# A change to a kernel

A Trainium2 kernel in raw Bass. Each change is traced through the code before it is run; then its result is given, and at the end why.

## The inputs

From the reference program:

~~~python
D_MODEL = 1024
BATCH = 1
SEQ = 512
DEPTH = 2
HEAD_DIM = 64
N_HEADS = D_MODEL // HEAD_DIM
N_KV_HEADS = 4
GRID_W = 64
NA_ROWS_MAX = 8
NA_COLS = 16
WINDOW = 128
BLOCK = 128
N_BUCKETS = 32
MAX_EXACT = 8
MAX_DISTANCE = 128
D_FF = 4 * D_MODEL
N_MIXERS = 2
N_A_LAYERS = (DEPTH + 1) // 2
N_B_LAYERS = DEPTH // 2
EPS = 1e-6
kernel_name = "hybrid_natten_swa_sqrelu_encoder"
_drawn_inputs = setup_inputs
def setup_inputs(seed: int = 0) -> dict:
    key = jax.random.key(seed)
    ks = jax.random.split(key, 14)
    f32 = jnp.float32
    D = D_MODEL
    kvd = N_KV_HEADS * HEAD_DIM
    res_scale = (2 * DEPTH) ** -0.5
    return {
        "x": jax.random.normal(ks[0], (BATCH, SEQ, D), f32),
        "mix_norm": 1.0 + 0.01 * jax.random.normal(ks[1], (DEPTH, D), f32),
        "mlp_norm": 1.0 + 0.01 * jax.random.normal(ks[2], (DEPTH, D), f32),
        "final_norm": 1.0 + 0.01 * jax.random.normal(ks[3], (D,), f32),
        "na_w_qkv": jax.random.normal(ks[4], (N_A_LAYERS, D, 3 * D), f32) * D ** -0.5,
        "na_rpb": 0.1 * jax.random.normal(ks[5], (N_A_LAYERS, N_HEADS, 2 * NA_ROWS_MAX - 1, 2 * NA_COLS - 1), f32),
        "na_w_o": jax.random.normal(ks[6], (N_A_LAYERS, D, D), f32) * D ** -0.5 * res_scale,
        "swa_w_qkv": jax.random.normal(ks[7], (N_B_LAYERS, D, D + 2 * kvd), f32) * D ** -0.5,
        "swa_sinks": 0.5 * jax.random.normal(ks[8], (N_B_LAYERS, N_HEADS), f32),
        "swa_w_o": jax.random.normal(ks[9], (N_B_LAYERS, D, D), f32) * D ** -0.5 * res_scale,
        "t5_rel_table": 0.1 * jax.random.normal(ks[10], (N_BUCKETS, N_HEADS), f32),
        "mlp_w_in": jax.random.normal(ks[11], (DEPTH, D, D_FF), f32) * D ** -0.5,
        "mlp_w_out": jax.random.normal(ks[12], (DEPTH, D_FF, D), f32) * D_FF ** -0.5 * res_scale,
    }
def setup_inputs(seed=0):
    import zlib
    import numpy as np
    out = dict(_drawn_inputs(seed))
    spreads = {}
    factors = {'mix_norm': 8.0,
     'mlp_norm': 6.749,
     'final_norm': 36.432,
     'na_rpb': 7.66,
     'swa_sinks': 8.0,
     't5_rel_table': 33.43}
    for name, (base, spread) in spreads.items():
        noise = np.random.default_rng([zlib.crc32(name.encode()), seed]).standard_normal(out[name].shape)
        drawn = base * np.exp(spread * noise) if base else spread * noise
        out[name] = __import__('jax').numpy.asarray(drawn.astype(out[name].dtype))
    for name, factor in factors.items():
        out[name] = (out[name] * factor).astype(out[name].dtype)
    return out
~~~

## The kernel

This version passes the check below. Parts that the changes do not touch are left out, as marked.

~~~python
import numpy as np
from contextlib import ExitStack
import concourse.bass as bass
from concourse import mybir
F32 = mybir.dt.float32
F32R = mybir.dt.float32r
ALU = mybir.AluOpType
ACT = mybir.ActivationFunctionType
P = 128
D, SEQ, FF = 1024, 512, 4096
HD, HEADS, KV = 64, 16, 4
TURN = 32
ROWS, COLS = 8, 64
NA_COLS = 16
KT = D // P
# ... lines 16 to 21 left out
QC = COLS // QT
# ... lines 23 to 36 left out
UNIT = 6 * P
CH_NA, CH_NAO, CH_MLP0 = 0, 24, 32
CH_SW, CH_SWO, CH_MLP1 = 64, 76, 84
# ... lines 40 to 42 left out
QUARTERS, GROUPS, PAIRS_K = 4, 4, 4
IN_STAGES = [range(0, 9), range(9, 17), range(17, 25), range(25, 32)]
FEW = SEQ // 2
QUAD = PAIRS_K * P
# ... lines 47 to 50 left out
def in_tile(n):
    quarter, at = divmod(n, 8)
    return 8 * quarter + at // 2 + 4 * (at % 2)
def in_place(m, n):
    tile = in_tile(n)
    return IN_MLP[m] + 32 * (tile // 16) + tile % 16
# ... lines 57 to 73 stand in the diff
       for m in range(2) for q in range(QUARTERS) for i, (g, r) in enumerate(run_order(m, q))}
EARLY = 4
EARLY_BLOCKS = ([(g, k) for g in (0, 1) for k in range(4)]
# ... lines 77 to 79 left out
LAST_OUT = 24
SW_PRODUCTS = (15, 17, 22, 23, 24, 0, 5, 10, 13, 15)
SW_EARLY = [[], [], [], [], [0, 1], [2], [3], [4], [5], [6], [7], [], [8, 9], [10, 11], [12], [13]]
# ... lines 83 to 90 stand in the diff
    def __init__(self, a, b=0, i=None):
        self.a, self.b, self.i = a, b, i
    def __add__(self, n):
        return At(self.a + n, self.b, self.i)
    def __mul__(self, n):
        return At(self.a * n, self.b * n, self.i)
    @property
    def v(self):
        return self.a if self.i is None or self.b == 0 else self.i * self.b + self.a
    @property
    def half(self):
        return At(self.a // 2, self.b // 2, self.i)
    @property
    def odd(self):
        return self.a % 2
def encoder(nc, xT, wstream, gains, rpb, sinks, rel_table, na_mask, onehot, out):
# ... lines 107 to 109 left out
    with ExitStack() as ctx:
        def sb(name, shape, dt=F32):
            return ctx.enter_context(nc.sbuf_tensor(name, shape, dt))
        def sem(name):
            return ctx.enter_context(nc.semaphore(name))
# ... lines 115 to 119 left out
        room = sb("room", [P, 12 * SEQ])
# ... lines 121 to 136 left out
        scaled = room[:, 8 * SEQ:10 * SEQ].rearrange("p (n s) -> p n s", n=2)
        o_raw, o_tok = (room[:, at * FEW:(at + 1) * FEW].rearrange("p (h j d) -> p h j d", h=2, j=2) for at in (20, 21))
        bias_flat = d_raw[:].rearrange("p a b -> p (a b)")
        bias_m = bias_flat.rearrange("p (g i c r) -> p g i c r", g=2, i=QT, c=WC)
        rpb_pad = bias_flat[0:HEADS, 0:RPB_R * PITCH].rearrange("h (r u) -> h r u", u=PITCH)
        rpb_in = bias_flat[0:HEADS, RPB_R * PITCH:RPB_R * (PITCH + RPB_C)].rearrange("h (r u) -> h r u", u=RPB_C)
        w_sums = room[:, 0:4 * SEQ]
# ... lines 144 to 150 stand in the diff
        rstd = sb("rstd", [P, SEQ])
        first_std = sb("first_std", [P, QT])
        ident, ones = sb("ident", [P, P]), sb("ones", [P, P])
        mask = sb("mask", [P, QT, WC])
        gain = sb("gain", [P, NORMS * KT])
# ... lines 156 to 162 left out
        last_std, pick = sb("last_std", [P, 2, 2]), sb("pick", [P, 3])
        sw_sink, sw_nsink = sb("sw_sink", [P, 2, 2]), sb("sw_nsink", [P, 2, 2])
        acc = [ctx.enter_context(nc.psum_tensor(f"acc{n}", [P, SEQ], F32)) for n in range(2)]
        s_ps = ctx.enter_context(nc.psum_tensor("s_ps", [P, 2, 512], F32))
        pt_ps = ctx.enter_context(nc.psum_tensor("pt_ps", [P, 8, P], F32))
# ... lines 168 to 175 left out
        y_stored, sinks_placed, rpb_reversed = sem("y_stored"), sem("sinks_placed"), sem("rpb_reversed")
# ... lines 177 to 182 left out
        d_hi_made, d_split = sem("d_hi_made"), sem("d_split")
        hidden_summed, u_hi_made, u_split = sem("hidden_summed"), sem("u_hi_made"), sem("u_split")
        run_done, run_taken, first_added = sem("run_done"), sem("run_taken"), sem("first_added")
# ... lines 186 to 188 left out
        x_prepared, h_split, sq_cleared = sem("x_prepared"), sem("h_split"), sem("sq_cleared")
# ... lines 190 to 192 left out
        stat_done, std_made, rstd_made = sem("stat_done"), sem("std_made"), sem("rstd_made")
# ... lines 194 to 205 left out
        y_made = sem("y_made")
        last_rstd_done = sem("last_rstd_done")
        x_gained = sem("x_gained")
        half_tokens = [slice(0, SEQ // 2), slice(SEQ // 2, SEQ)]
        last_stats = [acc[n][:, 0:2] for n in range(2)]
        last_rstd = [acc[n][:, FEW:SEQ] for n in range(2)]
# ... lines 212 to 225 left out
        def flat(t):
            return t.rearrange("p a b -> p (a b)")
# ... lines 228 to 243 left out
        def sw_probs(n, hh):
            blocks = SW_BLOCKS[n][1]
            at = (n % 2) * UNIT + blocks * P * hh
# ... lines 247 to 278 left out
            return (w_raw if g % 2 else d_raw)
        def run_bank(gi, r):
# ... lines 281 to 287 stand in the diff
                return flat(om_ps[:, n, 0:2, :])
            return flat(pt_ps[:, 4 * n:4 * n + 2, :])
        def square_at(k):
            return room[:, (4, 4, 5, 8, 9, 10, 11, 4)[k] * SEQ:(5, 5, 6, 9, 10, 11, 12, 5)[k] * SEQ]
        def x_quarter(g, i, j):
            return x[:, 2 * g + i, half_tokens[j]]
        block = ctx.enter_context(nc.Block())
        @block.sync
        def _(sp):
            def load_weights(c, place=None):
                if c.a >= 2 or c.b:
                    sp.wait_ge(w_split, (c + -1).v)
                sp.dma_start(w_raw[:, c.odd, :], wstream[c.v if place is None else place]).then_inc(w_landed[c.odd], 16)
            def turn_inverse(p):
                sp.wait_ge(inv_turned, p + 2)
                if p >= 1:
                    sp.wait_ge(o_scaled, p)
                for q in range(P // TURN):
                    sp.dma_start(rden_dram[:, TURN * q:TURN * (q + 1)], sw_turned[TURN * q:TURN * q + HEADS // 2, :]).then_inc(rden_stored, 16)
                sp.wait_ge(rden_stored, (p + 1) * (16 * (P // TURN)))
# ... lines 308 to 312 left out
            for k in range(2):
                sp.dma_start(x[:, k, :], xT[k]).then_inc(x_landed[k], 16)
            sp.dma_start(rpb_in[:], rpb).then_inc(rpb_landed, 16)
            load_weights(At(1))
            for k in range(2, KT):
                sp.dma_start(x[:, k, :], xT[k]).then_inc(x_landed[k], 16)
            def load_behind_group(c, place, gi):
                sp.wait_ge(d_split, 4 * gi + 4)
                sp.dma_start(w_raw[:, c % 2, :], wstream[place]).then_inc(w_landed[c % 2], 16)
            def load_group(m, q, g):
                gi = 16 * m + 4 * q + g
                if gi >= 2:
                    sp.wait_ge(d_split, 4 * gi - 4)
                if (q, g) == (0, 0):
                    sp.wait_ge(logits_made, UNITS_NA)
                    sp.wait_ge(o_split, HEADS + 2 * PAIRS * m)
                ahead = IN_STAGES[q][-2:]
                for i in range(2) if g != 1 or ahead[0] % 2 == 0 else (1, 0):
                    if g == 1:
                        sp.wait_ge(w_split, (CH_MLP0, CH_MLP1)[m] + ahead[ahead[0] % 2 != i] + 1)
                    sp.dma_start(raw_rows(q, g)[:, i, :], wstream[out_place(m, q, 2 * g + i)]).then_inc(d_landed[g % 2][i], 16)
# ... lines 334 to 357 left out
            for n in range(6, 8):
                load_weights(At(CH_SW + n), CH_SW + SW_SHIFT + n)
            for m in range(1, PAIRS + 1):
                if m > 1:
                    turn_inverse(m - 2)
                load_weights(At(m + CH_SW + 7), m + CH_SW + SW_SHIFT + 7)
            turn_inverse(PAIRS - 1)
# ... lines 365 to 376 stand in the diff
            nc.gpsimd.memset(ident[:], 0.0).then_inc(pool_filled, 1)
            pool.wait_ge(pool_filled, 2)
# ... lines 379 to 404 left out
            def split_weights(c):
                pool.wait_ge(w_hi_made, c + 1)
                pool.wait_ge(w_split, c)
                nc.gpsimd.tensor_tensor(w_lo[:, c % 2, :], w_raw[:, c % 2, :], f32(w_hi[:, c % 2, :]),
                                        ALU.subtract).then_inc(w_split, 1)
            def load_t5_bias(pair):
                heads = bass.ds((pair * 2).v, 2)
                for a in range(P // QC):
                    at = P - QC - QC * a
# ... lines 414 to 476 left out
        def _(pe):
# ... lines 478 to 485 left out
            def part(c, g, tile, ks, k0=0, first=True, last=True, taken=False, bank=None, weights=None):
                hi, lo = weights or (w_hi[:, c.odd, :], w_lo[:, c.odd, :])
                bank = acc[g.odd][:] if bank is None else bank
# ... lines 489 to 509 left out
            def early_part(ch, gr, heads_before, start, stop):
                heads = 0
                for n in range(start, stop):
# ... lines 513 to 522 left out
                    bank = acc[g][:] if g < 2 else s_ps[:, g - 2, :]
# ... lines 524 to 640 left out
            def output_projection(ch, gr, heads_before, start, with_table):
                early_part(ch, gr, heads_before, start, LAST_OUT)
                if with_table:
                    pe.wait_ge(table_landed, 16 * 2)
                    outputs_read(At(UNITS_NA))
                    nc.tensor.matmul(flat(misc_ps[:])[0:HEADS, 0:RELS], table[:], onehot_sb[:], start=True,
                                     stop=True).then_inc(t5_product, 1)
                early_part(ch, gr, heads_before, LAST_OUT, len(EARLY_BLOCKS))
                for n in range(2):
                    pe.wait_ge(acc_taken, gr + n + 1)
# ... lines 651 to 669 stand in the diff
                for b in range(2):
                    ins = nc.tensor.transpose(last_rstd[n][:, b * P:(b + 1) * P], last_std[:, n, b:b + 1].to_broadcast([P, P]), ident[:])
                ins.then_inc(last_rstd_done, 1)
            def run(m, q, g, r, ks=range(PAIRS_K)):
                gi, quarter = 16 * m + 4 * q + g, 4 * m + q
                before = {2: 1, 7: 6, 4: 7, 3: 5}
                resumed = r in before and not apart(m, q, g, r)
                if ks[0] == 0:
                    pe.wait_ge(d_split, 4 * gi + WEIGHTS_PIECE[r])
# ... lines 679 to 687 stand in the diff
                for k in ks:
                    if g == 0:
                        pe.wait_ge(u_split, 3 * (4 * quarter + k) + HIDDEN_PIECE[r])
                    b = slice((own * PAIRS_K + k) * P, (own * PAIRS_K + k + 1) * P)
                    parts = w_parts[:, weights_half(q, g), :, b]
                    ins = product(run_bank(gi, r), (parts[:, 0, :], parts[:, 1, :]), (uh[:, k, other, :], ul[:, k, other, :]),
                                  k == 0 and not resumed, k == PAIRS_K - 1, resumed)
                if ks[-1] == PAIRS_K - 1:
                    ins.then_inc(run_done, 1)
            def mlp(m, norm):
                c0 = (CH_MLP0, CH_MLP1)[m]
                for q, stage in enumerate(IN_STAGES):
                    for n in stage:
                        c = At(c0 + n)
                        if n == 0:
                            part_after_norm(c, c, norm)
                        else:
# ... lines 705 to 719 stand in the diff
                for k in range(6):
                    pe.wait_ge(h_low, KT * n + k + 1)
# ... lines 722 to 756 left out
            def sw_values(p, g):
                pe.wait_ge(pt_split, (sw_unit(p, 2 * g + 1) + 1).v)
                pe.wait_ge(o_summed, (p + HEADS).v)
                dst = flat(sw_bank(g)).rearrange("p (h u q) -> p h u q", h=2, u=2)
# ... lines 761 to 847 left out
        def _(act):
            def split_weights(c):
                if c.a >= 2:
                    act.wait_ge(w_used, (c + -1).v)
                act.wait_ge(w_landed[c.odd], ((c.half + 1) * 16).v)
                nc.scalar.copy(w_hi[:, c.odd, :], w_raw[:, c.odd, :]).then_inc(w_hi_made, 1)
# ... lines 854 to 863 left out
            def gain_of(n, k):
                at = k + KT * n
# ... lines 866 to 886 left out
            def tile_high(g, e, dst, order=None):
                act.wait_ge(acc_taken, (g + 1).v)
                src = scaled[:, e.odd, :]
                if order is not None:
                    dst, src = order[0](dst), order[1](src)
# ... lines 892 to 966 left out
            def output_projection(ch, gr, norm):
                split_weights(At(ch + EARLY))
                for k in range(KT):
                    prepare_x(norm, At(k), lambda: act.wait_ge(acc_taken, gr + k + 1))
                    if k in SPLIT_AFTER:
                        split_weights(At(ch + SPLIT_AFTER[k]))
# ... lines 973 to 996 stand in the diff
                nc.scalar.copy(chunk_parts(0, half)[:, c % 2, :], w_raw[:, c % 2, :]).then_inc(w_hi_made, 1)
            def group_high(m, q, g, piece):
                gi, quarter, raw = 16 * m + 4 * q + g, 4 * m + q, raw_rows(q, g)
                c0 = (CH_MLP0, CH_MLP1)[m]
                if g >= 2:
                    act.wait_ge(run_done, RUN[quarter, g - 2, {1: 1, 2: 5, 3: 4, 4: 3}[piece]])
                elif g == 0 and q:
                    act.wait_ge(run_done, RUNS * quarter)
                elif g == 1 and piece > 2:
                    stage = IN_STAGES[q]
                    last = [max(n for n in stage if (c0 + n) % 2 == odd) for odd in range(2)]
                    act.wait_ge(w_used, c0 + last[piece == 3] + 1)
                elif g == 1 and q:
                    act.wait_ge(run_done, RUN[quarter - 1, 3, 2])
# ... lines 1011 to 1023 left out
            def prepare_tile(m, k):
                n = 2 * m + 2
                act.wait_ge(run_taken, RUN[4 * m + 3, k // 2, 4 if k == KT - 1 else 3])
                if m == 0:
                    nc.scalar.activation(h_hi[:, k, :], x[:, k, :], ACT.Copy, scale=gain[:, KT * n + k:KT * n + k + 1])
                if k == KT - 1:
                    act.wait_ge(h_split, KT * n + 2)
                nc.scalar.activation(square_at(k) if k else sqsum[:], x[:, k, :], ACT.Square).then_inc(x_prepared, 1)
            def square(m, n):
                c = (CH_MLP0, CH_MLP1)[m] + n
                at = hidden[:, n % 4, :]
                act.wait_ge(acc_taken, c + 1)
                nc.scalar.activation(at, at, ACT.Square).then_inc(squared, 1)
            def hidden_high(m, n):
# ... lines 1038 to 1042 left out
                nc.scalar.copy(uh[:, k, 0, :], first[:, 0:FEW]).then_inc(u_hi_made, 1)
# ... lines 1044 to 1046 left out
            def mlp(m, norm):
                c0 = (CH_MLP0, CH_MLP1)[m]
                deviation(norm)
                for q, stage in enumerate(IN_STAGES):
                    ends = q == QUARTERS - 1
# ... lines 1052 to 1067 left out
                    for g in range(GROUPS):
                        if g < GROUPS - 1:
                            for piece in range(3 if ends and g == 0 else 1, 5):
                                group_high(m, q, g + 1, piece)
                        elif not ends:
                            square(m, 8 * q + 8)
                            for n in IN_STAGES[q + 1][0:2]:
                                chunk_high(c0 + n, (q + 1) % 2, run_done, RUN[4 * m + q, 2, 3 if n % 2 == 0 else 4])
# ... lines 1076 to 1082 stand in the diff
                                    gained(k)
                if m == 1:
                    last_norm()
# ... lines 1086 to 1104 left out
            def sw_pt_high(p, n):
                act.wait_ge(pt_done, (sw_unit(p, n) + 1).v)
                nc.scalar.copy(sw_pt_part(0, n), pt_ps[:, 0:2 * SW_BLOCKS[n][1], :]).then_inc(pt_hi_made, 1)
# ... lines 1108 to 1146 left out
            for k in range(KT):
                act.wait_ge(x_landed[k], 16)
                nc.scalar.activation(h_hi[:, k, :], x[:, k, :], ACT.Copy, scale=gain[:, k:k + 1]).then_inc(first_hi, 1)
                if k >= 3:
                    act.wait_ge(h_split, k - 2)
                nc.scalar.activation(first_square(k), x[:, k, :], ACT.Square).then_inc(x_prepared, 1)
# ... lines 1153 to 1158 left out
                    na_step(At(2 + n, 2, i))
            na_step(At(8), dense=False)
            na_o_shift(At(7), 1)
# ... lines 1162 to 1169 stand in the diff
            split_weights(At(CH_SW + 4))
            v_high(At(UNITS_NA), v_hi[:, 0:4, :, :])
            split_weights(At(CH_SW + 5))
            keys_high(1)
            nc.scalar.activation(one[:, 0:1], ones[:, 0:1], ACT.Exp)
            split_weights(At(CH_SW + 6))
# ... lines 1176 to 1191 left out
        def _(dve):
            def split_weights(c):
                dve.wait_ge(w_hi_made, (c + 1).v)
                nc.vector.tensor_tensor(w_lo[:, c.odd, :], w_raw[:, c.odd, :], f32(w_hi[:, c.odd, :]),
                                        ALU.subtract).then_inc(w_split, 1)
            def clear_squares(n):
                nc.vector.memset(sqsum[:], 0.0).then_inc(sq_cleared, 1)
            def finish_x(n, k):
                tile = k + KT * n
                dve.wait_ge(x_prepared, (tile + 1).v)
                if n < NORMS - 1:
                    nc.vector.scalar_tensor_tensor(out=h_lo[:, k.v, :], in0=x[:, k.v, :],
                                                   scalar=gain[:, bass.ds(tile.v, 1)], in1=f32(h_hi[:, k.v, :]),
                                                   op0=ALU.mult, op1=ALU.subtract).then_inc(h_low, 1)
                dve.wait_ge(sq_cleared, CLEARED[n])
                if tile.a >= 1:
                    dve.wait_ge(h_split, tile.v)
                nc.vector.tensor_tensor(sqsum[:], sqsum[:], probs[:, SEQ * k.odd:SEQ * (k.odd + 1)],
                                        ALU.add).then_inc(h_split, 1)
            def reciprocal_deviation(n):
                dve.wait_ge(std_made, n + 1)
                nc.vector.reciprocal(rstd[:], rstd[:]).then_inc(rstd_made, 1)
                dve.wait_ge(rstd_made, n + 1)
            def scale(c, g, dst, factor, op=ALU.mult, order=lambda t: t, bank=None):
                bank = acc[g.odd][:] if bank is None else bank
# ... lines 1217 to 1327 left out
            def add_to_x(c, g, k):
                dve.wait_ge(w_used, (c + 1).v)
                nc.vector.tensor_tensor(x[:, k.v, :], acc[g.odd][:], x[:, k.v, :], ALU.add).then_inc(acc_taken, 1)
            def add_early(ch, done_before, k):
# ... lines 1332 to 1335 left out
                bank = acc[k][:] if k < 2 else s_ps[:, k - 2, :]
                nc.vector.tensor_tensor(x[:, k, :], bank, x[:, k, :], ALU.add).then_inc(acc_taken, 1)
            def output_projection(ch, gr, norm):
                def add(k):
# ... lines 1340 to 1344 left out
                add(0)
                for k in range(KT):
                    if k < EARLY - 1:
                        add(k + 1)
                    elif k >= EARLY:
                        add(k)
# ... lines 1351 to 1374 stand in the diff
                                        ALU.subtract).then_inc(w_split, 1)
            def weight_sum(m, q, g, n):
                gi, raw = 16 * m + 4 * q + g, raw_rows(q, g)
                s1, s2, s3, s4 = (w_sums[:, k * QUAD:(k + 1) * QUAD] for k in range(4))
                a11, a12, a21, a22 = (raw[:, k // 2, k % 2 * QUAD:(k % 2 + 1) * QUAD] for k in range(4))
                if n == 1:
                    dve.wait_ge(logits_made, UNITS_NA + 4 * PAIRS * m)
                    if gi:
                        dve.wait_ge(d_split, 4 * gi - 2)
                    dve.wait_ge(d_landed[g % 2][1], 16 * (gi // 2 + 1))
                    nc.vector.tensor_tensor(s1, a21, a22, ALU.add).then_inc(sums_made, 1)
                elif n == 3:
                    if gi:
                        dve.wait_ge(d_split, 4 * gi)
                    dve.wait_ge(d_landed[g % 2][0], 16 * (gi // 2 + 1))
                    nc.vector.tensor_tensor(s3, a11, a21, ALU.subtract).then_inc(sums_made, 1)
                elif n == 2:
                    dve.wait_ge(sums_made, 4 * gi + 1)
                    nc.vector.tensor_tensor(s2, s1, a11, ALU.subtract).then_inc(sums_made, 1)
                else:
                    dve.wait_ge(sums_made, 4 * gi + 3)
                    nc.vector.tensor_tensor(s4, a12, s2, ALU.subtract).then_inc(sums_made, 1)
            def group_low(m, q, g, piece):
                gi, raw = 16 * m + 4 * q + g, raw_rows(q, g)
                dve.wait_ge(d_hi_made, 4 * gi + piece)
                if piece == 1:
                    at, end, src = 4, 5, raw[:, 0, 0:QUAD]
                elif piece == 2:
                    at, end, src = 5, 7, w_sums[:, 0:2 * QUAD]
                elif piece == 3:
                    at, end, src = 2, 4, raw[:, :, QUAD:2 * QUAD]
                else:
                    at, end, src = 0, 2, w_sums[:, 2 * QUAD:4 * QUAD]
# ... lines 1408 to 1410 left out
                nc.vector.tensor_tensor(low, src, f32(high), ALU.subtract).then_inc(d_split, 1)
            def add_first_run(m, g, n):
                once = first_run[:, g, :]
                if n == 0:
                    dve.wait_ge(run_taken, RUN[4 * m + 3, g, 1])
                    at = x[:, 2 * g + 1, :].rearrange("p (j t) -> p j t", j=2)
                    nc.vector.tensor_tensor(at, at, once[:, None, :].to_broadcast([P, 2, FEW]), ALU.add).then_inc(first_added, 1)
                else:
                    dve.wait_ge(run_taken, RUN[4 * m + 3, g, 6])
                    nc.vector.tensor_tensor(x_quarter(g, 0, 1), x_quarter(g, 0, 1), once, ALU.add).then_inc(first_added, 1)
            def add_square(m, k):
                tile = KT * (2 * m + 2) + k
                dve.wait_ge(x_prepared, tile + 1)
                if k > 1:
                    dve.wait_ge(h_split, tile)
                nc.vector.tensor_tensor(sqsum[:], sqsum[:], square_at(k), ALU.add).then_inc(h_split, 2 if k == 1 else 1)
            def take_run(m, q, g, r):
                gi, quarter = 16 * m + 4 * q + g, 4 * m + q
                dve.wait_ge(run_done, RUN[quarter, g, r])
                bank = run_bank(gi, r)
                if r == 1:
                    dst = first_run[:, g, :]
                    if q == 0:
                        nc.vector.tensor_copy(dst, bank).then_inc(run_taken, 1)
                        return
                    dve.wait_ge(run_taken, RUN[quarter - 1, g, 1])
                    if q == QUARTERS - 1 and g == 0:
                        nc.vector.tensor_tensor(dst, bank, dst, ALU.add)
                        dst = x_quarter(0, 0, 0)
                        dve.wait_ge(run_taken, RUN[quarter - 1, 0, 2])
                else:
                    i, j = {2: (0, 0), 6: (0, 1), 3: (0, 1), 4: (1, 0), 5: (1, 1), 7: (1, 1)}[r]
                    dst = x_quarter(g, i, j)
                    if q == QUARTERS - 1 and r in (4, 5, 7):
                        dve.wait_ge(first_added, 2 * (4 * m + g) + 1)
                    if q == QUARTERS - 1 and r == 3:
                        dve.wait_ge(first_added, 2 * (4 * m + g) + 2)
                    same = {2: (2,), 4: (4,), 6: (6, 3), 3: (6, 3), 5: (5, 7), 7: (5, 7)}[r]
                    if apart(m, q, g, r):
                        same = (6, 3, 5) if g else (2, 1)
# ... lines 1451 to 1456 stand in the diff
                    dve.wait_ge(first_added, 2 * (4 * m + g) + 2)
                    ins = nc.vector.tensor_tensor(other, bank, other, ALU.add)
                ins.then_inc(run_taken, 1)
            def take_hidden(m, n):
# ... lines 1461 to 1464 left out
                nc.vector.scalar_tensor_tensor(out=hidden[:, n % 4, :], in0=acc[c % 2][:], scalar=0.0, in1=rstd[:],
                                               op0=ALU.max, op1=ALU.mult).then_inc(acc_taken, 1)
            def hidden_sums(m, n):
                pair = 16 * m + n // 2
                at = n % 4 - 1
# ... lines 1470 to 1476 left out
                nc.vector.tensor_tensor(t_sums[:, 1, :], second[:, FEW:SEQ], t_sums[:, 0, :], ALU.subtract).then_inc(hidden_summed, 1)
                dve.wait_ge(hidden_summed, 3 * pair + 2)
                nc.vector.tensor_tensor(t_sums[:, 3, :], second[:, 0:FEW], t_sums[:, 1, :], ALU.subtract).then_inc(hidden_summed, 1)
            def hidden_low(m, n):
# ... lines 1481 to 1483 left out
                nc.vector.tensor_tensor(ul[:, k, 0, :], first[:, 0:FEW], f32(uh[:, k, 0, :]), ALU.subtract).then_inc(u_split, 1)
# ... lines 1485 to 1489 left out
            def finish_h(n, k):
                tile = KT * n + k
                dve.wait_ge(x_prepared, tile + 1)
                nc.vector.scalar_tensor_tensor(out=h_lo[:, k, :], in0=x[:, k, :], scalar=gain[:, tile:tile + 1],
                                               in1=f32(h_hi[:, k, :]), op0=ALU.mult, op1=ALU.subtract).then_inc(h_low, 1)
# ... lines 1495 to 1515 stand in the diff
                    finish_h(2, {3: 0, 5: 1, 7: 2, 8: 3}[slot])
            def mlp(m, norm):
                c0 = (CH_MLP0, CH_MLP1)[m]
                reciprocal_deviation(norm)
                for q, stage in enumerate(IN_STAGES):
                    ends = q == QUARTERS - 1
                    for n in stage:
                        if n == 8 * q + 8:
                            continue
                        take_hidden(m, n)
                        if n == 0:
# ... lines 1527 to 1532 stand in the diff
                        elif n == 8 * q + 2:
                            for k in (1, 3, 2, 4):
                                weight_sum(m, q, 0, k)
                            group_low(m, q, 0, 1)
                        elif n == 8 * q + 4:
                            for piece in range(2, 5):
                                group_low(m, q, 0, piece)
                        elif n == 8 * q + 6 and ends:
                            for k in (1, 3, 2, 4):
# ... lines 1542 to 1555 stand in the diff
                            if slot == 0:
                                take_hidden(m, 8 * q + 8)
                            elif slot in (3, 5):
                                chunk_low(c0 + IN_STAGES[q + 1][slot // 4], (q + 1) % 2)
                        elif m == 0 and slot in (4, 6):
# ... lines 1561 to 1572 stand in the diff
                        add_square(0, k)
                    for k in (6, 7):
                        finish_h(2, k)
                    for k in range(4, KT):
                        add_square(0, k)
            def token_reciprocal(n, count):
                dve.wait_ge(std_made, n + 1)
                nc.vector.reciprocal(first_std[:], first_std[:]).then_inc(rstd_made, 1)
                dve.wait_ge(first_rstd_made, count)
            def sw_logits(p, n):
# ... lines 1583 to 1590 left out
                at = (kb - n + 1) * P
# ... lines 1592 to 1597 left out
            def sw_inverse(p):
# ... lines 1599 to 1601 left out
                nc.vector.tensor_tensor(dens, flat(rsum[:, slots, :]), flat(esink[:]), ALU.add).then_inc(den_made, 1)
                dve.wait_ge(den_made, (made + 1).v)
                dve.wait_ge(inv_turned, (p + 1).v)
                nc.vector.reciprocal(sw_inv[:, 0:HEADS // 2], dens).then_inc(den_made, 1)
# ... lines 1606 to 1681 left out
            nc.vector.tensor_copy(idle_b[:].rearrange("p (a b) -> p a b", a=QT),
                                  ones[:, None, :].to_broadcast([P, QT, P])).then_inc(idle_made, 1)
# ... lines 1684 to 1705 left out
            nc.vector.tensor_scalar(nsink[:], sink[:], -1.0, None, ALU.mult).then_inc(nsink_made, 1)
            nc.vector.memset(t5_row, LOWEST).then_inc(t5_cleared, 1)
            dve.wait_ge(t5_cleared, 1)
            dve.wait_ge(t5_product, 1)
            nc.vector.tensor_copy(t5_row[:, P - 1:P - 1 + RELS], flat(misc_ps[:])[0:HEADS, 0:RELS]).then_inc(t5_made, 1)
            clear_squares(1)
# ... lines 1712 to 1720 stand in the diff
            queries_low(At(0))
            scale(At(CH_SW + 2), At(GR_SW + 2), vT[:, :], 1.0)
            split_weights(At(CH_SW + 4))
            v_low(At(UNITS_NA), v_hi[:, 0:4, :, :], v_lo[:, 0:4, :, :])
            scale_tile(At(CH_SW + 3), At(GR_SW + 3), At(TI_SW + 2), 1.0)
            split_weights(At(CH_SW + 5))
# ... lines 1727 to 1817 left out
~~~

## The check

Each version is built for the chip and then run in the instruction-level simulator with its race detector on. The run must end, and the outputs must be finite and agree with the reference within bounds. A version can fail by a data race, a semaphore race, a deadlock, NaN or inf, wrong values, a read of memory that it has not written, or a refusal by the build. The simulator fills memory that was never written with NaN and refuses most reads of bytes that still belong to an earlier tile.

## Change 1, to the kernel above

~~~diff
--- before.py
+++ after.py
@@ -57,17 +57,19 @@
 def out_place(m, q, tile):
     return IN_MLP[m] + 32 * (q // 2) + 16 + 2 * tile + q % 2
 def run_order(m, q):
-    order = [(0, 1), (0, 6), (0, 5), (0, 2), (0, 7)]
-    if q == QUARTERS - 1:
-        order = [(0, 1), (0, 2), (0, 6), (0, 5), (0, 7)]
+    ends = q == QUARTERS - 1
+    order = [(0, 6), (0, 1), (0, 2), (0, 5), (0, 4), (0, 7)] if ends else [(0, 1), (0, 6), (0, 5), (0, 2), (0, 7)]
     for g in range(1, GROUPS):
-        order += [(g, 1), (g, 6), (g - 1, 4), (g - 1, 3), (g, 5), (g, 7), (g, 2)]
+        order += [(g, 1), (g, 6)] + [(0, 4)] * (g == 1 and not ends) + [(g - 1, 4)] * (g > 1) + [(g - 1, 3), (g, 5), (g, 7), (g, 2)]
     order += [(3, 3), (3, 4)]
     if (m, q) == (1, 3):
-        order[-9:] = [(3, 1), (3, 6), (2, 4), (3, 2), (3, 7), (2, 3), (3, 4), (3, 5), (3, 3)]
+        order[-9:] = [(3, 1), (3, 6), (2, 4), (3, 7), (3, 2), (3, 4), (2, 3), (3, 5), (3, 3)]
     return order
 def apart(m, q, g, r):
-    return (q, g, r) == (3, 0, 2) or (m, q, g, r) == (1, 3, 3, 3)
+    return (q, g) == (3, 0) and r in (2, 4) or (m, q, g, r) == (1, 3, 3, 3)
+HALF_SQUARES = [(4, 0), (5, 1), (5, 0), (6, 0), (7, 0), (4, 1), (7, 1), (6, 1)]
+HALF_ADDS = [(4, 0), (5, 1), (5, 0), (6, 0), (4, 1), (7, 1)]
+LAST_TILE = (7, 6)
 CLEARED = {0: 1, 1: 2, 3: 3}
 RUNS = 7 * GROUPS
 RUN = {(4 * m + q, g, r): RUNS * (4 * m + q) + i + 1
@@ -83,8 +85,7 @@
 NA_EARLY = [(0, 8), (8, 14), (14, 20)]
 SPLIT_AFTER = {0: 5, 2: 6, 4: 7, 6: 8, 7: 9}
 UNITS_NA = 2 * PAIRS
-FIRST_STORES = [(0, 2), (2, 4), (4, 6), (6, 8)]
-LAST_STORES = [(0, 1), (1, 2), (2, 4), (4, 6), (6, 8)]
+STORES = [(0, 2), (2, 4), (4, 6), (6, 8)]
 TI_NA, TI_SW = 0, 16
 NORMS = 5
 class At:
@@ -144,7 +145,7 @@
         t_sums = room[:, 4 * SEQ:6 * SEQ].rearrange("p (n s) -> p n s", n=4)
         first_run = room[:, 6 * SEQ:8 * SEQ].rearrange("p (g s) -> p g s", g=GROUPS)
         hidden = room[:, 8 * SEQ:12 * SEQ].rearrange("p (n s) -> p n s", n=4)
-        last_square = room[:, 0:2 * SEQ].rearrange("p (n s) -> p n s", n=2)
+        half_squares = room[:, 0:4 * SEQ].rearrange("p (n s) -> p n s", n=8)
         uh, ul = (t[:].rearrange("p a b -> p (a b)").rearrange("p (k n s) -> p k n s", k=PAIRS_K, n=7) for t in (u_hi, u_lo))
         onehot_sb = sb("onehot_sb", [32, RELS])
         sqsum = sb("sqsum", [P, SEQ])
@@ -281,7 +282,7 @@
             m, q, g = gi // 16, gi // 4 % 4, gi % 4
             n = gi % 2
             if apart(m, q, g, r):
-                return s_ps[:, 1 - n, 0:FEW]
+                return flat(pt_ps[:, 4 - 4 * n:6 - 4 * n, :]) if r == 4 else s_ps[:, 1 - n, 0:FEW]
             if r in (1, 2):
                 return s_ps[:, n, 0:FEW]
             if r in (5, 3):
@@ -365,12 +366,12 @@
             for c in range(CH_SWO + 4, CH_MLP1):
                 load_weights(At(c), c + SW_SHIFT)
             load_mlp(1)
-            for n, stores in enumerate((FIRST_STORES, LAST_STORES)):
-                for k, end in stores:
+            for n in range(2):
+                for k, end in STORES:
                     sp.wait_ge(y_made, KT * n + end)
                     sp.dma_start(out[k:end, :, half_tokens[n]].rearrange("k p t -> p k t"),
                                  x[:, k:end, half_tokens[n]]).then_inc(y_stored, 16)
-            sp.wait_ge(y_stored, 16 * (len(FIRST_STORES) + len(LAST_STORES)))
+            sp.wait_ge(y_stored, 16 * 2 * len(STORES))
         @block.gpsimd
         def _(pool):
             nc.gpsimd.memset(rpb_pad[:], 0.0).then_inc(pool_filled, 1)
@@ -651,19 +652,17 @@
                     part(At(ch + EARLY + n), At(gr + EARLY + n), u_tile, ALL, taken=True)
                 for n in range(2, 4):
                     part(At(ch + EARLY + n), At(gr + EARLY + n), u_tile, ALL)
-            def first_statistic_of_last():
-                pe.wait_ge(h_split, KT * NORMS - 2)
+            def last_statistics(n):
+                alone = (LAST_TILE[n], n)
                 pe.wait_ge(pool_filled, 4)
-                for n in range(2):
-                    for b in range(2):
-                        nc.tensor.matmul(last_stats[n], sqsum[:, (2 * n + b) * P:(2 * n + b + 1) * P],
-                                         pick[:, 1 - b:3 - b], start=b == 0, stop=False)
-            def last_statistics(n):
-                pe.wait_ge(x_prepared, KT * NORMS + 2 * n)
-                for k in range(2):
-                    for b in range(2):
-                        ins = nc.tensor.matmul(last_stats[n], last_square[:, k, (2 * n + b) * P:(2 * n + b + 1) * P],
-                                               pick[:, 1 - b:3 - b], start=False, stop=k == 1 and b == 1)
+                pe.wait_ge(h_split, KT * (NORMS - 1) + 4 + len([a for a in HALF_ADDS if n or not a[1]]))
+                for b in range(2):
+                    nc.tensor.matmul(last_stats[n], sqsum[:, (2 * n + b) * P:(2 * n + b + 1) * P],
+                                     pick[:, 1 - b:3 - b], start=b == 0, stop=False)
+                pe.wait_ge(x_prepared, KT * (NORMS - 1) + 4 + HALF_SQUARES.index(alone) + 1)
+                for b in range(2):
+                    ins = nc.tensor.matmul(last_stats[n], half_squares[:, HALF_SQUARES.index(alone), b * P:(b + 1) * P],
+                                           pick[:, 1 - b:3 - b], start=False, stop=b == 1)
                 ins.then_inc(stat_done, 1)
             def spread_rstd(n):
                 pe.wait_ge(rstd_made, NORMS + n)
@@ -679,9 +678,11 @@
                     if resumed:
                         pe.wait_ge(run_taken, RUN[quarter, g, before[r]])
                     elif apart(m, q, g, r):
-                        pe.wait_ge(run_taken, RUN[quarter, g - 1, 2] if g else RUN[quarter - 1, GROUPS - 1, 2])
-                    elif q == QUARTERS - 1 and (g, r) == (1, 1):
-                        pe.wait_ge(run_taken, RUN[quarter, 0, 2])
+                        pe.wait_ge(run_taken, RUN[quarter, g - 1, 2] if g else RUN[quarter - 1, GROUPS - 1, r])
+                    elif q == QUARTERS - 1 and g == 1 and r != 5:
+                        pe.wait_ge(run_taken, RUN[quarter, 0, {1: 2, 6: 4}[r]])
+                    elif q == QUARTERS - 1 and (g, r) == (2, 6):
+                        pe.wait_ge(run_taken, RUN[quarter, 0, 7])
                     elif gi >= 2:
                         pe.wait_ge(run_taken, RUN[(gi - 2) // 4, (gi - 2) % 4, {1: 2, 6: 4, 5: 3}[r]])
                 own, other = OWN_WEIGHTS[r], OWN_HIDDEN[r]
@@ -705,15 +706,15 @@
                             part(c, c, h_tile, ALL, weights=(chunk_parts(0, q % 2)[:, c.odd, :], chunk_parts(1, q % 2)[:, c.odd, :]))
                     ends = q == QUARTERS - 1
                     if ends:
-                        for r in (1, 6, 5, 2):
+                        for r in (6, 1, 2, 5, 4):
                             run(m, q, 0, r, range(PAIRS_K - 1))
                     for i, (g, r) in enumerate(run_order(m, q)):
-                        if (m, q, g, r) == (1, 3, 3, 3):
-                            first_statistic_of_last()
+                        run(m, q, g, r, range(PAIRS_K - 1 if ends and i < 5 else 0, PAIRS_K))
+                        if (m, q, g, r) == (1, 3, 2, 3):
                             last_statistics(0)
-                        run(m, q, g, r, range(PAIRS_K - 1 if ends and i < 4 else 0, PAIRS_K))
+                        elif (m, q, g, r) == (1, 3, 3, 5):
+                            spread_rstd(0)
                 if m == 1:
-                    spread_rstd(0)
                     last_statistics(1)
                     spread_rstd(1)
             def two_after_norm(c, g, n):
@@ -973,24 +974,34 @@
                 load_sqrt()
             def gained(k, t=slice(0, SEQ)):
                 nc.scalar.activation(x[:, k, t], x[:, k, t], ACT.Copy, scale=gain[:, 4 * KT + k:4 * KT + k + 1]).then_inc(x_gained, 1)
-            def last_half_square(i, n, r):
-                act.wait_ge(run_taken, RUN[7, 3, r])
-                nc.scalar.activation(last_square[:, i, half_tokens[n]], x[:, KT - 2 + i, half_tokens[n]], ACT.Square).then_inc(x_prepared, 1)
+            def last_half_square(k, n, r, quarter=7):
+                act.wait_ge(run_taken, RUN[quarter, k // 2, r])
+                nc.scalar.activation(half_squares[:, HALF_SQUARES.index((k, n)), :], x[:, k, half_tokens[n]],
+                                     ACT.Square).then_inc(x_prepared, 1)
             def last_deviation(n):
                 act.wait_ge(stat_done, NORMS + n)
                 nc.scalar.activation(last_std[:, n, :], last_stats[n], ACT.Sqrt, bias=eps[:], scale=1.0 / D).then_inc(std_made, 1)
             def last_norm():
+                act.wait_ge(d_split, 4 * 2 * 16)
+                last_half_square(4, 0, 2)
+                gained(4, half_tokens[0])
+                last_half_square(5, 1, 7)
+                gained(5, half_tokens[1])
                 load_sqrt()
-                last_half_square(0, 0, 2)
-                last_half_square(1, 0, 4)
-                last_half_square(1, 1, 5)
+                last_half_square(5, 0, 4)
+                gained(5, half_tokens[0])
+                last_half_square(6, 0, 2)
+                gained(6, half_tokens[0])
+                last_half_square(7, 0, 4)
+                gained(7, half_tokens[0])
+                last_half_square(4, 1, 3)
                 last_deviation(0)
-                last_half_square(0, 1, 3)
-                for i in range(2):
-                    gained(KT - 2 + i, half_tokens[0])
+                gained(4, half_tokens[1])
+                last_half_square(7, 1, 5)
+                gained(7, half_tokens[1])
+                last_half_square(6, 1, 3)
+                gained(6, half_tokens[1])
                 last_deviation(1)
-                for i in range(2):
-                    gained(KT - 2 + i, half_tokens[1])
             def chunk_high(c, half, free, count):
                 act.wait_ge(free, count)
                 act.wait_ge(w_landed[c % 2], (c // 2 + 1) * 16)
@@ -1076,7 +1087,7 @@
                         elif m == 0:
                             for n in range(2):
                                 chunk_high(CH_SW + n, 0, run_done, RUN[4 * m + q, 2, 4 if n else 3])
-                        if ends and g:
+                        if ends and g and not (m == 1 and g == GROUPS - 1):
                             for k in (2 * g - 2, 2 * g - 1):
                                 prepare_tile(m, k)
                                 if m == 1:
@@ -1162,8 +1173,8 @@
             na_o_high(At(7), 1)
             output_projection(CH_NAO, GR_NAO, 1)
             mlp(0, 1)
+            split_weights(At(CH_SW + 2))
             token_deviation(2, 2)
-            split_weights(At(CH_SW + 2))
             keys_high(0)
             split_weights(At(CH_SW + 3))
             queries_high(At(0))
@@ -1351,24 +1362,42 @@
                     finish_x(norm, At(k))
                     if k in SPLIT_AFTER:
                         split_weights(At(ch + SPLIT_AFTER[k]))
-            def last_norm():
-                def reciprocal(n):
-                    dve.wait_ge(std_made, NORMS + n)
-                    nc.vector.reciprocal(last_std[:, n, :], last_std[:, n, :]).then_inc(rstd_made, 1)
-                def result(n, k, end):
-                    t = half_tokens[n]
-                    spread = last_rstd[n].rearrange("p (o t) -> p o t", o=1).to_broadcast([P, 2, FEW])
-                    dve.wait_ge(last_rstd_done, n + 1)
-                    dve.wait_ge(x_gained, KT - 2 + 2 * n + (2 if end == KT else 0))
-                    nc.vector.tensor_tensor(x[:, k:end, t], x[:, k:end, t], spread[:, 0:end - k, :], ALU.mult).then_inc(y_made, end - k)
-                reciprocal(0)
-                for k, end in FIRST_STORES[0:2]:
-                    result(0, k, end)
-                reciprocal(1)
-                for k, end in FIRST_STORES[2:]:
-                    result(0, k, end)
-                for k, end in LAST_STORES:
-                    result(1, k, end)
+            def last_reciprocal(n):
+                dve.wait_ge(std_made, NORMS + n)
+                nc.vector.reciprocal(last_std[:, n, :], last_std[:, n, :]).then_inc(rstd_made, 1)
+            def add_half(k, n):
+                at = HALF_ADDS.index((k, n))
+                square = HALF_SQUARES.index((k, n))
+                dve.wait_ge(x_prepared, KT * (NORMS - 1) + 4 + square + 1)
+                dve.wait_ge(h_split, KT * (NORMS - 1) + 4 + at)
+                nc.vector.tensor_tensor(sqsum[:, half_tokens[n]], sqsum[:, half_tokens[n]], half_squares[:, square, :],
+                                        ALU.add).then_inc(h_split, 1)
+            def result(n, i):
+                (k, end), t = STORES[i], half_tokens[n]
+                spread = last_rstd[n].rearrange("p (o t) -> p o t", o=1).to_broadcast([P, 2, FEW])
+                dve.wait_ge(last_rstd_done, n + 1)
+                dve.wait_ge(x_gained, max(4 + HALF_SQUARES.index((j, n)) + 1 if j >= 4 else j + 1 for j in range(k, end)))
+                nc.vector.tensor_tensor(x[:, k:end, t], x[:, k:end, t], spread, ALU.mult).then_inc(y_made, end - k)
+            def last_norm(slot):
+                if slot < 3:
+                    add_square(1, slot + 1)
+                if slot == 2:
+                    add_half(4, 0)
+                elif slot in (3, 4, 5):
+                    add_half(*HALF_ADDS[slot - 2])
+                elif slot == 6:
+                    last_reciprocal(0)
+                elif slot == 7:
+                    add_half(4, 1)
+                    result(0, 0)
+                    add_half(7, 1)
+                elif slot == 8:
+                    result(0, 1)
+                    result(0, 2)
+                    last_reciprocal(1)
+                    result(0, 3)
+                    for i in range(4):
+                        result(1, i)
             def chunk_low(c, half):
                 dve.wait_ge(w_hi_made, c + 1)
                 nc.vector.tensor_tensor(chunk_parts(1, half)[:, c % 2, :], w_raw[:, c % 2, :], f32(chunk_parts(0, half)[:, c % 2, :]),
@@ -1451,6 +1480,10 @@
                     earlier = [RUN[k, g, s] for k in range(4 * m, quarter + 1) for s in same if RUN[k, g, s] < RUN[quarter, g, r]]
                     if earlier:
                         dve.wait_ge(run_taken, max(earlier))
+                if (q, g, r) == (3, 0, 7):
+                    nc.vector.tensor_tensor(dst, bank, dst, ALU.add)
+                    dst = x_quarter(0, 1, 0)
+                    dve.wait_ge(run_taken, RUN[quarter, 0, 4])
                 ins = nc.vector.tensor_tensor(dst, bank, dst, ALU.add)
                 if (m, q, g, r) == (1, 3, 3, 5):
                     other = x_quarter(g, 0, 1)
@@ -1495,21 +1528,20 @@
             def prepare_group(m, q, g, cycle, slot):
                 early = q == QUARTERS - 1 and g == 1
                 if slot == 0 and not early:
-                    for k in (1, 3, 2):
+                    for k in (1, 3, 2)[(q, g) == (QUARTERS - 1, 2):]:
                         weight_sum(m, q, g, k)
                 elif slot == 1 and not early:
                     group_low(m, q, g, 1)
                     weight_sum(m, q, g, 4)
                 elif slot == 2 and not early:
                     group_low(m, q, g, 2)
-                elif slot == (4 if cycle else 3):
+                elif slot == (4 if cycle or q == QUARTERS - 1 else 3):
                     group_low(m, q, g, 3)
-                elif slot == (5 if cycle else 4):
+                elif slot == (5 if cycle or q == QUARTERS - 1 else 4):
                     group_low(m, q, g, 4)
             def finish_tiles(m, slot):
                 if m == 1:
-                    if slot in (1, 2, 3, 6, 7):
-                        add_square(1, {1: 1, 2: 2, 3: 3, 6: 4, 7: 5}[slot])
+                    last_norm(slot)
                 elif slot == 2:
                     add_square(0, 1)
                 elif slot in (3, 5, 7, 8):
@@ -1527,6 +1559,8 @@
                             dve.wait_ge(w_split, c0 + 3)
                         elif n + 2 in stage:
                             chunk_low(c0 + n + 2, q % 2)
+                        if n == stage[-1]:
+                            weight_sum(m, q, 2, 1)
                         if n % 2:
                             hidden_sums(m, n)
                             hidden_low(m, n)
@@ -1542,14 +1576,16 @@
                                 weight_sum(m, q, 1, k)
                             group_low(m, q, 1, 1)
                             group_low(m, q, 1, 2)
-                    cycle = -1
+                    cycle = at = 0
                     for i, (g, r) in enumerate(run_order(m, q)):
-                        if r == 1:
+                        if r == 1 and g:
                             cycle, at = g, i
                         slot = i - at
                         if ends and cycle == 0 and slot == 3:
                             add_first_run(m, 0, 0)
                             add_first_run(m, 0, 1)
+                        if ends and cycle in (1, 2):
+                            take_run(m, q, g, r)
                         if cycle < GROUPS - 1:
                             prepare_group(m, q, cycle + 1, cycle, slot)
                         elif not ends:
@@ -1561,12 +1597,11 @@
                             chunk_low(CH_SW + slot // 6, 0)
                         if ends and cycle and slot in (1, 2):
                             add_first_run(m, cycle, slot - 1)
-                        take_run(m, q, g, r)
+                        if not (ends and cycle in (1, 2)):
+                            take_run(m, q, g, r)
                         if ends and cycle == GROUPS - 1:
                             finish_tiles(m, slot)
-                if m == 1:
-                    last_norm()
-                else:
+                if m == 0:
                     for k in (4, 5):
                         finish_h(2, k)
                     for k in (2, 3):
@@ -1712,9 +1747,9 @@
             output_projection(CH_NAO, GR_NAO, 1)
             dve.wait_ge(t5_stored, 16 * QC)
             mlp(0, 1)
+            split_weights(At(CH_SW + 2))
             token_reciprocal(2, 2)
             scale_tile(At(CH_SW), At(GR_SW), At(TI_SW), 1.0)
-            split_weights(At(CH_SW + 2))
             keys_low(0)
             scale_first_queries()
             split_weights(At(CH_SW + 3))
~~~

### Trace

Step 1. The hunks in order:
- `run_order`, `apart`, `HALF_SQUARES`, `HALF_ADDS`, `LAST_TILE`: a new order in quarter 3; run (3,0,4) gets its own bank.
- `STORES` replaces the two store lists.
- `half_squares` covers `room[:, 0:4*SEQ]`.
- `run_bank`: run (0,4) uses `pt_ps[:, 4:6]`.
- SP: stores by `STORES`.
- PE: `last_statistics` reads `sqsum` and `half_squares` into `acc[n][:, 0:2]`.
- PE `run`: new `run_taken` waits.
- PE `mlp`: early runs 6,1,2,5,4; the statistics move.
- ACT `last_norm`: eight half squares, each followed by `gained` apart from (4,1), whose `gained` follows `last_deviation(0)`.
- ACT `mlp`: no `prepare_tile` for k=4,5 when m=1.
- ACT and DVE: `split_weights(CH_SW+2)` moves ahead of the norm 2 deviation.
- DVE: `last_norm(slot)`, `add_half`, `result`; the extra add in `take_run`; `prepare_group` slots; an early `weight_sum(m,q,2,1)`; takes come first in cycles 1 and 2.

Step 2. Run order. Quarter 3 is 6 + 6 + 7 + 7 + 2 = 28 runs and the other quarters are 5 + 21 + 2 = 28, which equals `RUNS`. For (1,3) the last nine still name the same nine pairs, so every `RUN` key exists.

Step 3. Does run (0,4) on its own lose products? Previously run 4 resumed the bank of 6 and 7 and carried both into x quarter (1,0). Now it carries only its own product. At (3,0,7) `take_run` adds the bank (6+7) to (1,1), then sets `dst = x_quarter(0, 1, 0)` and adds it again, after `run_taken >= RUN[quarter, 0, 4]`. The arithmetic is restored for both values of m.

Step 4. PSUM banks in quarter 3. Five groups are open at once in the early loop: 6 in `pt_ps` 0:2, 1 in `s_ps` 0, 2 in `s_ps` 1, 5 in `om_ps` 0 and 4 in `pt_ps` 4:6. These are different banks, so no group start clears another's bits. Run (0,4) waits for RUN[quarter-1,3,4], the last user of its bank. Run (1,1) waits for (0,2), (1,6) for (0,4), and (2,6) for (0,7), each the last user. Run (1,5) takes the `gi >= 2` branch and waits for quarter 2's (3,3). Run (3,3) in `s_ps` 0 waits for (2,2). All have an owner.

Step 5. Can a DVE take wait for a `first_added` that DVE issues later? In cycle 0, slot 3 issues both adds before the take of (0,5). In cycle 1, the take of (1,6) is followed by add (1,0), the take of (0,3) by add (1,1), and then (1,5) needs the first of these. In cycle 2, (1,4) and (1,3) need cycle 1's adds. In cycle 3 the adds come at slots 1 and 2, and the first take that needs them is (3,7) at slot 3 for m=1 and (3,5) at slot 4 for m=0. Nothing blocks itself.

Step 6. Weight pieces. `if n == stage[-1]` might seem to fire in every quarter, but for q = 0, 1, 2 the last n is 8, 16, 24, which equals `8*q+8`, and `continue` removes it. At n = 31 in quarter 3, `weight_sum(m,3,2,1)` waits `d_split >= 4*gi-2`, which is 54 for m=0. Group 1's piece 2 reached that at n = 30. Slot 0 of cycle 1 then issues (3,2), so `sums_made` keeps its order 1,3,2,4. The SP call order inside `load_mlp` is not printed. `group_high` for group 2 waits for (0,1), (0,5), (0,4) and (0,3). Run 6 precedes 5, 2 precedes 4 and 7 precedes 3, so each overwritten piece is free.

Step 7. `half_squares` is 8*256 = 2048 columns, exactly the bytes of `w_sums`. ACT first waits `d_split >= 128`, and 32 groups of four pieces give 128. The last reader of `w_sums` is finished.

Step 8. Half squares on ACT run (4,0), (5,1), (5,0), (6,0), (7,0), (4,1), (7,1), (6,1), the order of the list. Their waits are (2,2), (2,7), (2,4), (3,2), (3,4), (2,3), (3,5) and (3,3), each the last writer of that quarter. `gained` therefore scales finished sums.

Step 9. `h_split` during the last norm. It starts at 32. `add_square(1,1)` adds 2, giving 34; k=2 gives 35 and k=3 gives 36. `add_half` follows `HALF_ADDS`: (4,0) gives 37, (5,1) 38, (5,0) 39, (6,0) 40, (4,1) 41, (7,1) 42. The wait inside `add_half`, `KT * (NORMS - 1) + 4 + at`, agrees: (6,0) waits for 39 and posts 40.

Step 10. PE in `last_statistics(0)` waits `h_split >= 32 + 4 + len([a for a in HALF_ADDS if n or not a[1]])`. With n = 0 the entries kept are (4,0), (5,0) and (6,0), three of them, so the threshold is 39. The increments are cumulative over both halves, and (5,1) stands before (5,0). At 39 the finished adds are (4,0), (5,1) and (5,0). The add of (6,0), which reads and writes `sqsum[:, 0:256]`, is not covered. The two matmuls that follow read `sqsum[:, 0:128]` and `sqsum[:, 128:256]`.

Step 11. Does another line order them? The PE runs before the call are (3,4), whose wait is `run_taken` of (3,7), and (2,3), whose wait is `run_taken` of (2,5). On DVE the add of (6,0) comes in slot 5, after the take of (3,4), so neither wait reaches it. The next PE wait, `x_prepared >= 32 + 4 + 4 + 1`, stands after both `sqsum` matmuls, and it counts ACT squares, not DVE adds. `pool_filled` is unrelated. The Trainium skill's architecture overview states that engines run in parallel and synchronise only through semaphores. So a PE read and a DVE write of the same SBUF bytes are unordered. If the read comes early, tile 6's square is missing from the first half's statistic.

Step 12. For n = 1 the filter keeps all six and gives 42, the final value, so that half is covered. Its lone square (6,1) has index 7, giving `x_prepared >= 44`, the total.

Step 13. Remaining places. `result(0,2)` needs `x_gained` max(5,7) = 7, and `gained` of (5,0) is the seventh. `last_reciprocal(0)` in slot 6 follows the take of (2,3), which frees ACT's (4,1) and then `last_deviation(0)`; PE's statistics need only the slot 5 adds. There is no cycle. Stores per half reach 2, 4, 6, 8, and the final wait is 16*8. For the moved `split_weights(CH_SW+2)`, ACT waits `w_used` for chunk CH_SW; the PE lines of `two_after_norm` are mostly left out, so the exact order cannot be checked.

Step 14. Ranking. The banks, the Winograd sums and the slot order hold. The fault is the threshold 39 where the add of (6,0) posts 40. The access pair lacks an order in the program itself, so a race detector should report it whatever the timing. Wrong values would only follow on some schedules. The forecast is a data race on `sqsum` between the DVE add of (6,0) and the PE statistic of the first half.

Verdict before the run: it fails with a data race (chance of passing: 7 in 100).

### Result

The version failed with a data race.

~~~text
RaceCondition: Single-core race (core 0)
WRITE(sqsum) without proper synchronization with prior op READ(sqsum) which is PE instruction #6472, but this WRITE is only synchronized with PE instructions through #6459.
Prior Instruction I-7828 :  PE Matmult wait:S[h_split]>=39 out=[dt.float32@acc0_set:[[512, 128], [1, 2]]] in=[dt.float32@pick_set+1:[[3, 128], [1, 2]], dt.float32@sqsum_set:[[512, 128], [1, 128]]] start_tensor_calc=True stop_tensor_calc=False tile_size=(128, 128) tile_position=(0, 0) 
Current Instruction I-12564 : DVE TensorTensor wait:S[h_split]>=39 out=[dt.float32@sqsum_set:[[512, 128], [1, 256]]] in=[dt.float32@sqsum_set:[[512, 128], [1, 256]], dt.float32@room_set+768:[[6144, 128], [1, 256]]] op=AluOpType.add  update:S[h_split]++1
~~~

## Trying a fix

Step 10 found this fault. The PE Matmult that waits for `h_split` 39 and reads `sqsum` is `last_statistics(0)`. The DVE TensorTensor over 256 columns, also waiting for 39, is the add of (6,0), which posts 40. The threshold must count positions in `HALF_ADDS`.

~~~diff
--- before.py
+++ after.py
@@ -656,5 +656,5 @@
                 alone = (LAST_TILE[n], n)
                 pe.wait_ge(pool_filled, 4)
-                pe.wait_ge(h_split, KT * (NORMS - 1) + 4 + len([a for a in HALF_ADDS if n or not a[1]]))
+                pe.wait_ge(h_split, KT * (NORMS - 1) + 4 + max(i + 1 for i, a in enumerate(HALF_ADDS) if n or not a[1]))
                 for b in range(2):
                     nc.tensor.matmul(last_stats[n], sqsum[:, (2 * n + b) * P:(2 * n + b + 1) * P],
~~~

The position of (6,0) is 3, so the first statistic now waits for 40, the value its add posts; later adds touch only the other half. The second threshold stays 42. That add sits in slot 5 and needs only the take of (3,2), so no cycle with `last_reciprocal(0)` arises. What remains is a fault in the closing results that the race hid; their `x_gained` counts agree with the printed order. Chance of passing: 90 in 100.

The patched version passed the check.

The pass confirms 40 as the first threshold; the patched version was not run on a chip. The patch cures the fault and gives up no part of the change: the add of (6,0) must precede the read anyway, and 42 stays. One correction: the add "needs only the take of (3,2)", but DVE also issues it after the take of (3,4), and it waits for `h_split` 39. The moved `split_weights` passed only with the rest.

## Why change 1 failed

The deciding rule is the Trainium skill's architecture overview: engines synchronise only through semaphores. The counts are the code's. A count over both halves covers an add only once it reaches the value which that add posts.

Before the change every add covered all of `sqsum`, and `first_statistic_of_last` waited for `KT * NORMS - 2`, 38, which the last of them posted. A chip (not run) could drop tile 6's square from the first half's statistic and scale those tokens wrongly.

The trace in hindsight. The forecast was right, and by the real cause. Steps 10 and 11 decided it: the first found the threshold one short, the second excluded every other wait between the two engines. Step 13 is inexact where it says that PE's statistics "need only the slot 5 adds": as printed, `last_statistics(0)` waits for the slot 4 add, which posts 39, and also for `x_prepared` 41, the square of (7,0), which needs the take of (3,4). DVE makes that take in slot 5, before `last_reciprocal(0)`, so there is still no cycle. The recounts agree: 28 runs per quarter, `d_split` 128, `h_split` 36 to 42, `x_prepared` 41 and 44. The message names the pair that step 14 forecast, and the pass of the patched version bears out step 12's 42 for the second half, which the patch keeps. Step 13 left the moved `split_weights(At(CH_SW + 2))` open because most lines of `two_after_norm` are left out; the patch does not touch it, and the patched version passed the simulator.

To carry over. When one cumulative semaphore counts interleaved work for two halves, derive each half's wait from the position of its last item in issue order, not from the number of items that belong to that half.
